# A change to a kernel

A Trainium2 kernel in Tile. Each change is traced through the code before it is run; then its result is given, and at the end why.

## The inputs

From the reference program:

~~~python
D_MODEL = 1024
BATCH = 1
SEQ = 1024
DEPTH = 1
D_MIX = D_MODEL
ATT_HEADS = 8
ATT_KV_HEADS = 2
ATT_HEAD_DIM = D_MIX // 16
ATT_WIDTH = ATT_HEADS * ATT_HEAD_DIM
ATT_KV_WIDTH = ATT_KV_HEADS * ATT_HEAD_DIM
WINDOW = 128
MLSTM_HEADS = 4
MLSTM_WIDTH = D_MIX - ATT_WIDTH
MLSTM_HEAD_DIM = MLSTM_WIDTH // MLSTM_HEADS
MLSTM_CHUNK = 64
QK_CONV_WIDTH = 4
IN_COLS = ATT_WIDTH + 2 * ATT_KV_WIDTH + 4 * MLSTM_WIDTH + 2 * MLSTM_HEADS
X_HEADS = 4
X_HEAD_DIM = D_MODEL // X_HEADS
MEM_LEN = 256
D_FF = 2816
FFN_CONV_WIDTH = 3
RMS_EPS = 1e-6
NEG_BIG = -1e30
kernel_name = 'hybrid_swa_mlstm_convffn_block'
_drawn_inputs = setup_inputs
def setup_inputs(seed: int = 0) -> dict:
    key = jax.random.key(seed)
    ks = jax.random.split(key, 22)
    f32 = jnp.float32
    def nrm(k, shape, scale):
        return jax.random.normal(k, shape, f32) * scale
    def gain(k, shape):
        return 1.0 + 0.02 * jax.random.normal(k, shape, f32)
    L = DEPTH
    f_bias = jnp.linspace(3.0, 6.0, MLSTM_HEADS, dtype=f32)
    return {
        'x': nrm(ks[0], (BATCH, SEQ, D_MODEL), 1.0),
        'mem': nrm(ks[1], (BATCH, MEM_LEN, D_MODEL), 1.0),
        'norm_mix_g': gain(ks[2], (L, D_MODEL)),
        'w_in': nrm(ks[3], (L, D_MODEL, IN_COLS), D_MODEL ** -0.5),
        'b_gate_if': jnp.concatenate(
            [nrm(ks[4], (L, MLSTM_HEADS), 0.1),
             f_bias[None] + nrm(ks[5], (L, MLSTM_HEADS), 0.1)], axis=-1),
        'conv_qk_w': nrm(ks[6], (L, QK_CONV_WIDTH, 2 * MLSTM_WIDTH), QK_CONV_WIDTH ** -0.5),
        'conv_qk_b': nrm(ks[7], (L, 2 * MLSTM_WIDTH), 0.02),
        'attn_sinks': nrm(ks[8], (L, ATT_HEADS), 0.5),
        'w_out': nrm(ks[9], (L, D_MIX, D_MODEL), D_MIX ** -0.5),
        'norm_xattn_g': gain(ks[10], (L, D_MODEL)),
        'norm_mem_g': gain(ks[11], (L, D_MODEL)),
        'wq_x': nrm(ks[12], (L, D_MODEL, X_HEADS * X_HEAD_DIM), D_MODEL ** -0.5),
        'wkv_x': nrm(ks[13], (L, D_MODEL, 2 * X_HEADS * X_HEAD_DIM), D_MODEL ** -0.5),
        'wo_x': nrm(ks[14], (L, X_HEADS * X_HEAD_DIM, D_MODEL), D_MODEL ** -0.5),
        'norm_ffn_g': gain(ks[15], (L, D_MODEL)),
        'w_up': nrm(ks[16], (L, D_MODEL, 2 * D_FF), D_MODEL ** -0.5),
        'conv_ffn_w': nrm(ks[17], (L, FFN_CONV_WIDTH, D_FF), FFN_CONV_WIDTH ** -0.5),
        'conv_ffn_b': nrm(ks[18], (L, D_FF), 0.02),
        'w_down': nrm(ks[19], (L, D_FF, D_MODEL), D_FF ** -0.5),
        'norm_final_g': gain(ks[20], (D_MODEL,)),
    }
def setup_inputs(seed=0):
    import zlib
    import numpy as np
    out = dict(_drawn_inputs(seed))
    spreads = {}
    factors = {'norm_mix_g': 7.131,
     'conv_qk_b': 42.356,
     'attn_sinks': 39.88,
     'norm_xattn_g': 8.0,
     'norm_mem_g': 8.0,
     'norm_ffn_g': 10.735,
     'conv_ffn_b': 30.078,
     'norm_final_g': 25.684}
    for name, (base, spread) in spreads.items():
        noise = np.random.default_rng([zlib.crc32(name.encode()), seed]).standard_normal(out[name].shape)
        drawn = base * np.exp(spread * noise) if base else spread * noise
        out[name] = jnp.asarray(drawn.astype(out[name].dtype))
    for name, factor in factors.items():
        out[name] = (out[name] * factor).astype(out[name].dtype)
    return out
~~~

## The kernel

This version passes the check below. Parts that the changes do not touch are left out, as marked.

~~~python
from contextlib import ExitStack
import concourse.bass as bass
import concourse.tile as tile
from concourse import mybir
from concourse.masks import make_identity
from concourse._compat import with_exitstack
F32 = mybir.dt.float32
F32R = mybir.dt.float32r
AF = mybir.ActivationFunctionType
ALU = mybir.AluOpType
AX = mybir.AxisListType
PSUM = bass.MemoryType.PSUM
DRAM = bass.MemoryType.DRAM
P = 128
S = 1024
D = 1024
KT = D // P
NB = S // P
HALF = 512
NM = 256
FF = 2816
NFF = FF // P
EPS = 1e-6
AH = 8
HD = 64
MH = 4
MD = 128
XH = 4
SLOT = 1032
WSLOT = 1024
FGROUPS = [4, 4, 4, 4, 4, 2]
class Pinned:
    on = False
    def __init__(self, tc, eng):
        self.tc, self.eng, self.last = tc, eng, None
    def __getattr__(self, name):
        f = getattr(self.eng, name)
        def call(*a, **k):
            ins = f(*a, **k)
            if Pinned.on:
                self.tc.keep_in_program_order(ins)
                self.last = ins.ins
            return ins
        return call
# ... lines 45 to 51 left out
):
    nc = tc.nc
    V, A, G, T = [Pinned(tc, e) for e in (nc.vector, nc.scalar, nc.gpsimd, nc.tensor)]
    const = ctx.enter_context(tc.tile_pool(name="const", bufs=1))
    wpool = ctx.enter_context(tc.tile_pool(name="wpool", bufs=3))
    big = ctx.enter_context(tc.tile_pool(name="big", bufs=33, reuse_waits="tile"))
    scr = ctx.enter_context(tc.tile_pool(name="scr", bufs=1, space=DRAM))
    mm = ctx.enter_context(tc.tile_pool(name="mm", bufs=3, space=PSUM))
    sm = ctx.enter_context(tc.tile_pool(name="sm", bufs=5, space=PSUM))
    def slot(name, dt=F32, pool=None):
        return (pool or big).tile([P, SLOT], dt, tag="t", name=name)
    def full(name, dt=F32, pool=None):
        return slot(name, dt, pool)[:, :S]
    def ps_mm(name):
        return mm.tile([P, HALF], F32, tag="mm", name=name)
    def ps_sm(name):
        return sm.tile([P, HALF], F32, tag="sm", name=name)
    ident = const.tile([P, P], F32, name="ident")
    make_identity(nc, ident)
    ones = const.tile([P, P], F32, name="ones")
    V.memset(ones, 1.0)
    mhalf = const.tile([P, NB], F32, name="mhalf")
    V.memset(mhalf, -0.5)
    warm = const.tile([P, 1], F32, name="warm")
    A.activation(warm, ones[:, 0:1], AF.Square)
    gmix = const.tile([8, P], F32, name="gmix")
    A.dma_start(gmix, norm_mix_g.rearrange("o (k p) -> (o k) p", p=P))
    vec = const.tile([P, 160], F32, name="vec")
    pv = ps_sm("pvec0")
    T.transpose(pv[:, 0:8], gmix, ident[0:8, 0:8])
    V.tensor_copy(vec[:, 0:8], pv[:, 0:8])
    def col(i):
        return vec[:, i:i + 1]
    G_MIX, G_X, G_MEM, G_FFN, C_QK, B_QK, C_FF, B_FF = 0, 8, 16, 24, 32, 64, 72, 138
    def small_vectors():
        rowsA = const.tile([64, P], F32, name="rowsA")
        rowsB = const.tile([88, P], F32, name="rowsB")
        for r0, src in ((0, norm_xattn_g), (8, norm_mem_g), (16, norm_ffn_g)):
            G.dma_start(rowsA[r0:r0 + 8, :], src.rearrange("o (k p) -> (o k) p", p=P))
        G.dma_start(rowsA[24:56, :], conv_qk_w.rearrange("o t (k p) -> (o t k) p", p=P))
        G.dma_start(rowsA[56:64, :], conv_qk_b.rearrange("o (k p) -> (o k) p", p=P))
        G.dma_start(rowsB[0:66, :], conv_ffn_w.rearrange("o t (k p) -> (o t k) p", p=P))
        G.dma_start(rowsB[66:88, :], conv_ffn_b.rearrange("o (k p) -> (o k) p", p=P))
        G.dma_start(bgate, b_gate_if.partition_broadcast(P).rearrange("q o n -> q (o n)"))
        G.dma_start(sink, attn_sinks.partition_broadcast(P).rearrange("q o n -> q (o n)"))
        vec_rows.extend([rowsA, rowsB])
    vec_rows = []
    def vector_columns():
        rowsA, rowsB = vec_rows
        pv = ps_sm("pvec")
        T.transpose(pv[:, 0:64], rowsA, ident[0:64, 0:64])
        T.transpose(pv[:, 64:152], rowsB, ident[0:88, 0:88])
        V.tensor_copy(vec[:, 8:160], pv[:, 0:152])
        V.tensor_scalar(nsink, sink, -1.0, None, op0=ALU.mult)
    bgate = const.tile([P, 8], F32, name="bgate")
    sink = const.tile([P, 8], F32, name="sink")
    nsink = const.tile([P, 8], F32, name="nsink")
    wi = [0]
    def load_w(views, width):
        wi[0] += 1
        raw = wpool.tile([P, WSLOT], F32, tag="raw", name=f"raw{wi[0]}")
        hi = wpool.tile([P, WSLOT], F32R, tag="ws", name=f"whi{wi[0]}", bufs=6)
        lo = wpool.tile([P, WSLOT], F32R, tag="ws", name=f"wlo{wi[0]}", bufs=6)
        for fn, src in views:
# ... lines 116 to 122 left out
        return hi, lo
    def w_cols(w, c0, n, k0=0, kn=KT):
        src = w[k0 * P:(k0 + kn) * P, c0:c0 + n].rearrange("(k p) c -> p k c", p=P)
        hi, lo = load_w([(lambda t: t.rearrange("p (k c) -> p k c", k=kn), src)], kn * n)
        return [t[:, :kn * n].rearrange("p (k c) -> p k c", k=kn) for t in (hi, lo)]
    def three(ps, whi, wlo, ahi, alo, first, last, wstat=True):
        if wstat:
            T.matmul(ps, lhsT=whi, rhs=ahi, start=first, stop=False)
            T.matmul(ps, lhsT=whi, rhs=alo, start=False, stop=False)
            T.matmul(ps, lhsT=wlo, rhs=ahi, start=False, stop=last)
        else:
            T.matmul(ps, lhsT=ahi, rhs=whi, start=first, stop=False)
            T.matmul(ps, lhsT=ahi, rhs=wlo, start=False, stop=False)
            T.matmul(ps, lhsT=alo, rhs=whi, start=False, stop=last)
    def dense_T(w, act, name, n=S, order=None, mid=None):
        whi, wlo = w
        res = []
# ... lines 140 to 150 left out
    def split_psum(ps, hi, lo, scale=None):
        if scale is None:
            A.copy(hi, ps)
            V.tensor_tensor(lo, ps, hi.bitcast(F32), op=ALU.subtract)
        else:
            A.activation(hi, ps, AF.Copy, scale=scale)
            V.scalar_tensor_tensor(lo, ps, scale, hi.bitcast(F32), op0=ALU.mult, op1=ALU.subtract)
    def split_full(src, name):
        hi, lo = full(name + "h", F32R), full(name + "l", F32R)
        A.copy(hi, src)
        V.tensor_tensor(lo, src, hi.bitcast(F32), op=ALU.subtract)
        return hi, lo
    def rstd_of(dst, src):
        G.tensor_scalar(dst, src, 1.0 / D, EPS, op0=ALU.mult, op1=ALU.add)
        n = dst.shape[1]
        G.tensor_tensor(dst, dst, mhalf[:, 0:1].broadcast_to([P, n]) if n > NB else mhalf[:, :n], op=ALU.pow)
    x2d = x[0]
    xT_d = scr.tile([KT, P, S], F32, name="xT_d")
    x1_d = scr.tile([KT, P, S], F32, name="x1_d")
    x2_d = scr.tile([S, D], F32, name="x2_d")
    hid_d = scr.tile([NFF, P, S], F32, name="hid_d")
    gate_d = scr.tile([8, S], F32, name="gate_d")
    r1 = const.tile([P, NB], F32, name="r1")
    hT = [(full(f"hh{k}", F32R), full(f"hl{k}", F32R)) for k in range(KT)]
    ssq = const.tile([P, NB], F32, name="ssq")
# ... lines 176 to 179 left out
    def load_x(hf):
        for i in range(hf * 4, hf * 4 + 4):
            nc.sync.dma_start(xn[i], x2d[i * P:(i + 1) * P, :])
    Pinned.on = True
# ... lines 184 to 193 left out
    def squares(hf):
        for i in range(hf * 4, hf * 4 + 4):
            A.activation(junk, xn[i], AF.Square, accum_out=ssq[:, i:i + 1])
        hs = slice(hf * 4, hf * 4 + 4)
        rstd_of(r1[:, hs], ssq[:, hs])
    def transposed(hf, k):
        sl = slice(hf * HALF, (hf + 1) * HALF)
# ... lines 201 to 203 left out
        hi, lo = hT[k][0][:, sl], hT[k][1][:, sl]
        if k % 2 == 0:
            t = wpool.tile([P, WSLOT], F32, tag="ws", name=f"xs{hf}_{k}", bufs=6)
# ... lines 207 to 231 left out
    gat = const.tile([P, NB, 8], F32, name="gat")
    va = [None] * MH
    sg = [None] * MH
    def value_tile(h):
        va[h] = slot(f"va{h}")[:, :NB * 129].rearrange("p (c d) -> p c d", c=NB)
        V.memset(va[h][:, :, 128:129], 1.0)
    for h in (0, 1):
        value_tile(h)
    def first_values(i):
        ps = ps_mm(f"pvg{i}")
        sl = slice(i * P, (i + 1) * P)
        for k in range(KT):
            whi, wlo = vparts[k // 2]
            three(ps[:, 0:392], whi[:, k % 2, :], wlo[:, k % 2, :], hT[k][0][:, sl], hT[k][1][:, sl],
                  k == 0, k == KT - 1, wstat=False)
        for h in (0, 1):
            A.activation(va[h][:, i, 0:128], ps[:, h * P:(h + 1) * P], AF.Copy, scale=r1[:, i:i + 1])
        V.tensor_scalar(vs[:, i, :], ps[:, 256:384], r1[:, i:i + 1], None, op0=ALU.mult)
        V.scalar_tensor_tensor(gat[:, i, :], ps[:, 384:392], r1[:, i:i + 1], bgate,
                               op0=ALU.mult, op1=ALU.add)
# ... lines 252 to 257 left out
    Pinned.on = False
    for i in range(4, NB):
        first_values(i)
    def broadcast_r(r, name):
        dst = full(name)
        for h0 in range(2):
            pr = ps_sm(f"p{name}{h0}")
            for i in range(4):
                dg = const.tile([P, P], F32, tag="dg", name=f"dg{name}{h0}_{i}", bufs=2)
                V.tensor_scalar(dg, ident, r[:, h0 * 4 + i:h0 * 4 + i + 1], None, op0=ALU.mult)
                T.matmul(pr[:, i * P:(i + 1) * P], lhsT=ones, rhs=dg, start=True, stop=True)
            V.tensor_copy(dst[:, h0 * HALF:(h0 + 1) * HALF], pr)
        return dst
# ... lines 271 to 273 left out
    with ExitStack() as actx:
        ap = actx.enter_context(tc.tile_pool(name="ap", bufs=1, reuse_waits="tile"))
        fg = const.tile([P, NB, 4], F32, name="fg")
        V.tensor_copy(fg, gat[:, :, 4:8])
        e = const.tile([P, NB, 4], F32, name="e")
        V.scalar_tensor_tensor(e, fg, -1.0, fg, op0=ALU.mult, op1=ALU.max)
        A.activation(e, e, AF.Exp, scale=-1.0)
        z = const.tile([P, NB, 4], F32, name="z")
        V.tensor_scalar(z, e, 2.0, None, op0=ALU.add)
        V.reciprocal(z, z)
        V.tensor_tensor(z, z, e, op=ALU.mult)
        z2 = const.tile([P, NB, 4], F32, name="z2")
        V.tensor_tensor(z2, z, z, op=ALU.mult)
        pl = const.tile([P, NB, 4], F32, name="pl")
# ... lines 288 to 290 left out
        V.scalar_tensor_tensor(pl, pl, 1.0, z, op0=ALU.add, op1=ALU.mult)
        V.tensor_scalar(fg, fg, 0.0, None, op0=ALU.min)
# ... lines 293 to 295 left out
        for dst, src in ((iT, lambda i: gat[:, i, 0:4]), (lfT, lambda i: fg[:, i, :])):
# ... lines 297 to 302 left out
        V.tensor_tensor_scan(mrun, lfT, iT, 0.0, op0=ALU.add, op1=ALU.max)
# ... lines 304 to 307 left out
        V.tensor_tensor_scan(bcum, rst, lfT, 0.0, op0=ALU.mult, op1=ALU.add)
        gA = full("gA")[0:4, :]
        V.tensor_tensor(gA, bcum, mrun, op=ALU.subtract)
        G.dma_start(gate_d[0:4, :], gA)
        gB = full("gB")[0:4, :]
        V.tensor_tensor(gB, iT, bcum, op=ALU.subtract)
        mprev = const.tile([4, NB], F32, name="mprev")
# ... lines 315 to 321 left out
        A.activation(mrun, mrun, AF.Exp, scale=-1.0)
        tok = const.tile([P, 2, NB, 4], F32, name="tok")
        pg = ps_sm("pgt")
        for j, src in enumerate((gB, mrun)):
# ... lines 326 to 330 left out
        for h in range(MH):
# ... lines 332 to 371 left out
            W = abc.rearrange("p (c t) -> p c t", t=P)
# ... lines 373 to 379 left out
            C = None
            for hf in range(2):
# ... lines 382 to 386 left out
                sc = ap.tile([P, HALF], F32, tag="w2", name=f"sc{h}_{hf}", bufs=8)
# ... lines 388 to 393 left out
                kt = ap.tile([P, HALF], F32, tag="w2", name=f"kt{h}_{hf}", bufs=8)
# ... lines 395 to 399 left out
                for ci in range(4):
# ... lines 401 to 407 left out
                    if c < NB - 1:
                        pu = pn[:, 256:385]
                        T.matmul(pu, lhsT=kt[:, cs], rhs=va[h][:, c, :], start=True, stop=True)
                        Cn = ap.tile([P, 129], F32, tag="C", name=f"C{h}_{c}", bufs=3)
# ... lines 412 to 416 left out
                        C = Cn
                    dn = ap.tile([P, 1], F32, tag="dn", name=f"dn{h}_{c}", bufs=4)
# ... lines 419 to 422 left out
                    ho = ap.tile([P, P], F32, tag="ho", name=f"ho{h}_{c}", bufs=3)
# ... lines 424 to 428 left out
        for ps, h0, nn in dense_T(w_cols(win, 512, P), hT, "pk"):
# ... lines 430 to 438 left out
        bias8 = ap.tile([P, AH, 2 * P], F32, name="bias8")
        dist = full("dist")[:, :2 * P]
        G.iota(dist, pattern=[[-1, 2 * P]], base=P, channel_multiplier=1,
               allow_small_or_imprecise_dtypes=True)
        for h in range(AH):
            V.tensor_scalar(bias8[:, h, :], dist, -8.0 * 2.0 ** -(h + 1), None, op0=ALU.mult)
        G.affine_select(bias8, bias8, pattern=[[0, AH], [-1, 2 * P]], compare_op=ALU.is_ge,
                        fill=-8e30, base=P, channel_multiplier=1)
        G.affine_select(bias8, bias8, pattern=[[0, AH], [1, 2 * P]], compare_op=ALU.is_ge,
                        fill=-8e30, base=-1, channel_multiplier=-1)
        held, pos = None, [None]
        for j in range(4):
# ... lines 451 to 471 left out
            def scores(n0, j=j, qT=qT, skj=skj, nskj=nskj):
                lows = [0 if n else P for n in (n0, n0 + 1)]
                tag = f"{j}_{n0}"
                st = ap.tile([P, 24], F32, tag="st", name=f"st{tag}", bufs=4)
# ... lines 476 to 478 left out
                for g in range(2):
                    gs = slice(g * HD, (g + 1) * HD)
                    pss = ps_sm(f"ps{tag}_{g}").rearrange("p (b c) -> p b c", b=2)
                    sg_ = ap.tile([P, HALF], F32, tag="w2", name=f"sS{tag}_{g}", bufs=8)
# ... lines 483 to 492 left out
                V.scalar_tensor_tensor(nm, mx, -1.0, nskj.unsqueeze(2).broadcast_to([P, 2, 2]),
                                       op0=ALU.mult, op1=ALU.min)
                V.tensor_tensor(es, nm, skj.unsqueeze(2).broadcast_to([P, 2, 2]), op=ALU.add)
                A.activation(es, es, AF.Exp)
                for g in range(2):
                    for b_ in range(2):
                        lo = lows[b_]
                        A.activation(sS[g][:, b_, lo:], sS[g][:, b_, lo:], AF.Exp, bias=nm[:, g, b_:b_ + 1],
                                     accum_out=sums[:, g, b_:b_ + 1])
                V.tensor_tensor(den, sums, es, op=ALU.add)
                V.reciprocal(rd, den)
                return lows, tag, rd, sS
            def values(n0, got, j=j):
                lows, tag, rd, sS = got
                hf = n0 // 4
                if n0 % 4 == 0:
                    pos[0] = ps_sm(f"po{j}_{hf}")
                po = pos[0]
                for g in range(2):
                    gs = slice(g * HD, (g + 1) * HD)
                    pt = ps_sm(f"pt{tag}_{g}").rearrange("p (b k c) -> p b k c", b=2, k=2)
                    pT = ap.tile([P, HALF], F32, tag="w2", name=f"pT{tag}_{g}", bufs=8)
                    pT = pT.rearrange("p (b k c) -> p b k c", b=2, k=2)
                    for b_ in range(2):
# ... lines 517 to 519 left out
                        for kc in range(lo // P, 2):
                            T.transpose(pt[:, b_, kc, :], sS[g][:, b_, kc * P:(kc + 1) * P], ident)
                    if lows[0]:
                        A.copy(pT[:, 0, 1, :], pt[:, 0, 1, :])
                        A.copy(pT[:, 1], pt[:, 1])
                    else:
                        A.copy(pT, pt)
                    for b_ in range(2):
                        n, k0 = n0 + b_, lows[b_] // P
# ... lines 529 to 531 left out
                if n0 % 4 == 2:
                    sl = slice(hf * HALF, (hf + 1) * HALF)
                    if j < 3:
                        V.tensor_copy(cat[j][:, sl], po)
                        if hf and j == 2:
                            cat[j] = split_full(cat[j], f"c{j}")
                    else:
                        split_psum(po, cat[j][0][:, sl], cat[j][1][:, sl])
            for n0 in range(0, NB, 2):
                got = scores(n0)
                if held is not None:
                    held()
                held = lambda n0=n0, got=got, f=values: f(n0, got)
        held()
    ectx = ctx.enter_context(ExitStack())
    ep = ectx.enter_context(tc.tile_pool(name="ep", bufs=6, reuse_waits="tile"))
# ... lines 548 to 550 left out
    for i in range(2):
        t = full(f"mn{i}", pool=ep)
        nc.sync.dma_start(t, mem[0][i * P:(i + 1) * P, :])
        sq = full(f"msq{i}", pool=ep)
        rm = const.tile([P, 1], F32, name=f"rm{i}")
        A.activation(sq, t, AF.Square, accum_out=rm)
        rstd_of(rm, rm)
        A.activation(t, t, AF.Copy, scale=rm)
        mn.append(t)
    for k in range(KT):
        pt = ps_sm(f"ptm{k}")
        for i in range(2):
            T.transpose(pt[:, i * P:(i + 1) * P], mn[i][:, k * P:(k + 1) * P], ident)
        split_psum(pt[:, 0:NM], hm[k // 4][:, k % 4, :], hm[2 + k // 4][:, k % 4, :], col(G_MEM + k))
    hmk = [(hm[k // 4][:, k % 4, :], hm[2 + k // 4][:, k % 4, :]) for k in range(KT)]
    def split_gain(src, name, gain):
        hi, lo = full(name + "h", F32R), full(name + "l", F32R)
        for h0 in range(0, S, HALF):
            sl = slice(h0, h0 + HALF)
            split_psum(src[:, sl], hi[:, sl], lo[:, sl], gain)
        return hi, lo
    def residual_in(dram, ct, name, pool=None):
        t = full(name, pool=pool)
        nc.sync.dma_start(t, dram[ct])
        return t
    def square_sum(acc, src, first, eng=G):
        if first:
            A.activation(acc, src, AF.Square)
        else:
            t = full("sqt")
            w = src.shape[1]
            A.activation(t[:, :w], src, AF.Square)
            eng.tensor_tensor(acc, acc, t[:, :w], op=ALU.add)
    def rstd_cols(acc, name):
        pr = ps_sm(f"pr_{name}")
        for i in range(NB):
            T.matmul(pr[:, i:i + 1], lhsT=acc[:, i * P:(i + 1) * P], rhs=ones[:, 0:1], start=True, stop=True)
        r = const.tile([P, NB], F32, name=f"r_{name}")
        V.tensor_copy(r, pr[:, 0:NB])
        rstd_of(r, r)
        return r
    order = (4, 5, 6, 7, 0, 1, 2, 3)
    cs_ = {k: cat[k] if isinstance(cat[k], tuple) else split_full(cat[k], f"c{k}") for k in order}
    wout = w_out[0]
    sqx = full("sqx")
    hx = []
    late = []
    for ct in range(KT):
        c0 = ct * P
        views = []
        for j in range(4):
            for s_, r0 in ((0, HD * j), (HD, 256 + HD * j)):
                views.append((lambda t, j=j, s_=s_: t[s_:s_ + HD, j * P:(j + 1) * P], wout[r0:r0 + HD, c0:c0 + P]))
        views.append((lambda t: t.rearrange("p (k c) -> p k c", k=KT)[:, 4:8, :],
                      wout[512:1024, c0:c0 + P].rearrange("(k p) c -> p k c", p=P)))
        w = load_w(views, S)
        w = [t[:, :S].rearrange("p (k c) -> p k c", k=KT) for t in w]
        x1 = residual_in(xT_d, ct, f"x1_{ct}")
        for ps, h0, nn in dense_T(w, cs_, f"py{ct}", order=order):
            sl = slice(h0, h0 + nn)
            V.tensor_tensor(x1[:, sl], ps, x1[:, sl], op=ALU.add)
            square_sum(sqx[:, sl], x1[:, sl], ct == 0)
        A.dma_start(x1_d[ct], x1)
        late.append((ct, x1))
        if ct < 5 or ct == KT - 1:
            hx += [split_gain(t, f"hx{c}", col(G_X + c)) for c, t in late]
            late = []
    kx = [full(f"kx{q}", F32R).rearrange("p (t m) -> p t m", t=4) for q in range(4)]
    for ct in range(KT):
        for ps, _, nn in dense_T(w_cols(wkv, ct * P, P), hmk, f"pkx{ct}", n=NM):
            split_psum(ps, kx[ct // 4][:, ct % 4, :], kx[2 + ct // 4][:, ct % 4, :])
    vx = [full(f"vx{q}", F32R) for q in range(4)]
    for hf in range(2):
        pss = [ps_mm(f"pvx{hf}_{m}") for m in range(2)]
        for kk in range(4):
            whi, wlo = w_cols(wkv, 1024 + hf * HALF, HALF, k0=2 * kk, kn=2)
            for m in range(2):
                for k in range(2):
                    kg = 2 * kk + k
                    three(pss[m], whi[:, k, :], wlo[:, k, :], hmk[kg][0][:, m * P:(m + 1) * P],
                          hmk[kg][1][:, m * P:(m + 1) * P], kg == 0, kg == KT - 1, wstat=False)
        for m in range(2):
            split_psum(pss[m], vx[m][:, hf * HALF:(hf + 1) * HALF], vx[2 + m][:, hf * HALF:(hf + 1) * HALF])
    rx = rstd_cols(sqx, "x")
    rxs = const.tile([P, NB], F32, name="rxs")
    V.tensor_scalar(rxs, rx, 1.0 / 16.0, None, op0=ALU.mult)
    nrxs = const.tile([P, NB], F32, name="nrxs")
    V.tensor_scalar(nrxs, rx, -1.0 / 16.0, None, op0=ALU.mult)
    oT = []
    held, at = None, [None]
    with tc.tile_pool(name="xp", bufs=3, reuse_waits="tile") as xp:
        for h in range(XH):
            qx = []
            for s_ in range(2):
                ct = 2 * h + s_
                hi, lo = full(f"qxh{ct}", F32R), full(f"qxl{ct}", F32R)
                for ps, h0, nn in dense_T(w_cols(wq_x[0], ct * P, P), hx, f"pqx{ct}"):
                    split_psum(ps, hi[:, h0:h0 + nn], lo[:, h0:h0 + nn])
                qx.append((hi, lo))
            if h < XH - 1:
                o2 = [full(f"ox{h}_{d}", pool=ep) for d in range(2)]
            else:
                for c in range(4):
                    oT[c] = split_full(oT[c], f"o{c}")
                o2 = [(full(f"o{2 * h + d}h", F32R), full(f"o{2 * h + d}l", F32R)) for d in range(2)]
            def scores(i0, h=h, qx=qx):
                tag = f"x{h}_{i0}"
                pss = ps_sm(f"ps{tag}").rearrange("p (i m) -> p i m", i=2)
                st = xp.tile([P, 8], F32, tag="st", name=f"st{tag}", bufs=4)
                mx, nm, sums, rd = [st[:, 2 * q:2 * q + 2] for q in range(4)]
                sS = xp.tile([P, 2, NM], F32, tag="sS", name=f"sS{tag}", bufs=3)
                for ii in range(2):
                    sl = slice((i0 + ii) * P, (i0 + ii + 1) * P)
                    for s_ in range(2):
                        ct = 2 * h + s_
                        three(pss[:, ii, :], kx[ct // 4][:, ct % 4, :], kx[2 + ct // 4][:, ct % 4, :],
                              qx[s_][0][:, sl], qx[s_][1][:, sl], s_ == 0, s_ == 1, wstat=False)
                V.tensor_reduce(mx, pss, axis=AX.X, op=ALU.max)
                V.tensor_tensor(nm, mx, nrxs[:, i0:i0 + 2], op=ALU.mult)
                for ii in range(2):
                    A.activation(sS[:, ii, :], pss[:, ii, :], AF.Exp, bias=nm[:, ii:ii + 1],
                                 scale=rxs[:, i0 + ii:i0 + ii + 1], accum_out=sums[:, ii:ii + 1])
                V.reciprocal(rd, sums)
                for ii in range(2):
                    V.tensor_scalar(sS[:, ii, :], sS[:, ii, :], rd[:, ii:ii + 1], None, op0=ALU.mult)
                return tag, sS
            def values(i0, got, h=h, o2=o2):
                tag, sS = got
# ... lines 679 to 681 left out
                ath, atl = at[0]
                pt = ps_sm(f"pt{tag}").rearrange("p (m i t) -> p m i t", m=2, i=2)
                for m in range(2):
                    for ii in range(2):
                        T.transpose(pt[:, m, ii, :], sS[:, ii, m * P:(m + 1) * P], ident)
                sl = slice((i0 % 4) * P, (i0 % 4 + 2) * P)
                split_psum(pt.rearrange("p m i t -> p m (i t)"), ath[:, :, sl], atl[:, :, sl])
                if i0 % 4 == 2:
                    for d in range(2):
                        po = ps_sm(f"pox{h}_{hf}_{d}")
                        ds_ = slice((2 * h + d) * P, (2 * h + d + 1) * P)
                        for m in range(2):
                            three(po, vx[m][:, ds_], vx[2 + m][:, ds_], ath[:, m, :], atl[:, m, :], m == 0, m == 1)
                        sl = slice(hf * HALF, (hf + 1) * HALF)
                        if h < XH - 1:
                            A.copy(o2[d][:, sl], po)
                        else:
                            split_psum(po, o2[d][0][:, sl], o2[d][1][:, sl])
                    if hf and h == XH - 2:
                        for d in range(2):
                            oT[2 * h + d] = split_full(oT[2 * h + d], f"o{2 * h + d}")
            for i0 in range(0, NB, 2):
                got = scores(i0)
                if held is not None:
                    held()
                held = lambda i0=i0, got=got, f=values: f(i0, got)
            oT += o2
        held()
    os_ = oT
    ectx.close()
    cp = ctx.enter_context(tc.tile_pool(name="cp", bufs=8, reuse_waits="tile"))
    wup, wdn = w_up[0], w_down[0]
    def pair(name, pool=None):
        return full(name, pool=pool).rearrange("p (q t) -> p q t", q=2)
    turn = [0]
    def split_block(src, name):
        t = full(name, F32R)
        hi, lo = t[:, 0:HALF], t[:, HALF:S]
        A.copy(hi, src)
        turn[0] += 1
        (G if turn[0] % 2 else V).tensor_tensor(lo, src, hi.bitcast(F32), op=ALU.subtract)
        return hi, lo
    acts = {n: [None] * 4 for n in ("B11", "B21", "B22", "T1", "T2", "T3", "T4")}
    banks = [0]
    class Up:
        def __init__(self, f):
            self.f = f
            self.w = {}
            self.c1 = wpool.tile([P, WSLOT], F32, tag="raw", name=f"c1_{f}")
            self.load(self.c1, f * P)
        def load(self, t, c0):
            nc.sync.dma_start(t.rearrange("p (k c) -> p k c", k=KT),
                              wup[:, c0:c0 + P].rearrange("(k p) c -> p k c", p=P))
        def split(self, w, act):
            t = wpool.tile([P, WSLOT], F32R, tag="ws", name=f"w{self.f}_{act}", bufs=6)
            hi, lo = t[:, 0:HALF], t[:, HALF:S]
            A.copy(hi, w)
            G.tensor_tensor(lo, w, hi.bitcast(F32), op=ALU.subtract)
            self.w[act] = hi, lo
        def product(self, act):
            banks[0] += 1
            ps = (ps_mm if banks[0] % 8 < 3 else ps_sm)(f"pu{self.f}_{act}")
            hi, lo = self.w[act]
            for k in range(4):
                ks = slice(k * P, (k + 1) * P)
                three(ps, hi[:, ks], lo[:, ks], acts[act][k][0], acts[act][k][1], k == 0, k == 3)
            return ps
        def load_first(self):
            self.split(self.c1[:, 0:HALF], "B11")
            self.split(self.c1[:, HALF:S], "B21")
            if self.second is wpool:
                self.c2 = wpool.tile([P, WSLOT], F32, tag="raw", name=f"c2_{self.f}")
            else:
                self.c2 = full(f"c2_{self.f}", pool=self.second)
            self.load(self.c2, FF + self.f * P)
        def first(self, pool):
            self.p = [pair(f"p{self.f}_0", pool)]
            self.u = full(f"fu{self.f}", pool=pool)
            p1 = self.p[0][:, 0, :]
            A.copy(p1, self.product("B11"))
            V.tensor_tensor(self.u[:, 0:HALF], self.product("B21"), p1, op=ALU.add)
        def sums(self, s12, s34):
            a11, a12 = self.c1[:, 0:HALF], self.c1[:, HALF:S]
            a21, a22 = self.c2[:, 0:HALF], self.c2[:, HALF:S]
            s1, s2, s3, s4 = s12[:, 0, :], s12[:, 1, :], s34[:, 0, :], s34[:, 1, :]
            V.tensor_tensor(s1, a21, a22, op=ALU.add)
            V.tensor_tensor(s2, s1, a11, op=ALU.subtract)
            V.tensor_tensor(s4, a12, s2, op=ALU.subtract)
            V.tensor_tensor(s3, a11, a21, op=ALU.subtract)
            self.s = {"T1": s1, "T2": s2, "B22": s4, "T3": s3, "T4": a22}
        def step(self, act):
            if act not in self.w:
                self.split(self.s[act], act)
            ps = self.product(act)
            p1, u2 = [self.p[0][:, q, :] for q in range(2)]
            if act == "T1":
                self.p5 = ps
                return
            if act == "T2":
                V.tensor_tensor(u2, ps, p1, op=ALU.add)
                self.p.append(pair(f"p{self.f}_1", cp))
            u4, c22 = [self.p[1][:, q, :] for q in range(2)]
            if act == "T2":
                V.tensor_tensor(u4, self.p5, u2, op=ALU.add)
            if act == "B22":
                V.tensor_tensor(self.u[:, HALF:S], ps, u4, op=ALU.add)
            if act == "T3":
                V.tensor_tensor(c22, ps, u4, op=ALU.add)
                V.tensor_tensor(u2, ps, u2, op=ALU.add)
            if act == "T4":
                V.tensor_tensor(u4, ps, u2, op=ALU.add)
                self.end()
        def end(self):
            f, u = self.f, self.u
            acc = full(f"fa{f}", pool=cp)
            A.activation(acc, u, AF.Identity, scale=col(C_FF + 2 * NFF + f), bias=col(B_FF + f))
            for d in (1, 2):
                V.scalar_tensor_tensor(acc[:, d:], u[:, :S - d], col(C_FF + (2 - d) * NFF + f), acc[:, d:],
                                       op0=ALU.mult, op1=ALU.add)
            A.activation(acc, acc, AF.Silu)
            G.tensor_tensor(acc, acc, self.p[1].rearrange("p q t -> p (q t)"), op=ALU.mult)
            nc.sync.dma_start(hid_d[f], acc)
    Up.second = cp
    ups = []
    xps = [[], []]
    for hf in range(2):
        sl = slice(hf * HALF, (hf + 1) * HALF)
        nrm = pair(f"nrm{hf}")
        sqf, rfb = nrm[:, 0, :], nrm[:, 1, :]
        for k in range(4):
            xq = pair(f"x2_{hf}_{k}", cp)
            nc.sync.dma_start(xq, x1_d.rearrange("(q k) p t -> k p q t", q=2)[k][:, :, sl])
            st = full(f"x2s{hf}_{k}").rearrange("p (q c) -> p q c", q=2)
            for q in range(2):
                ct = k + 4 * q
                whi, wlo = w_cols(wo_x[0], ct * P, P)
                ps = ps_mm(f"pyx{hf}_{ct}")
                for kk in range(KT):
                    three(ps, whi[:, kk, :], wlo[:, kk, :], os_[kk][0][:, sl], os_[kk][1][:, sl],
                          kk == 0, kk == KT - 1)
                V.tensor_tensor(xq[:, q, :], ps, xq[:, q, :], op=ALU.add)
                square_sum(sqf, xq[:, q, :], ct == 0, V if ct == KT - 1 else G)
                pt = ps_sm(f"ptn{hf}_{k}_{q}")
                for i in range(4):
                    T.transpose(pt[:, i * P:(i + 1) * P], xq[:, q, i * P:(i + 1) * P], ident)
                A.copy(st[:, q, :], pt)
                nc.sync.dma_start(x2_d[sl, ct * P:(ct + 1) * P].rearrange("(i p) c -> p i c", p=P),
                                  st[:, q, :].rearrange("p (i c) -> p i c", c=P))
            xps[hf].append(xq)
        if hf:
            for f in range(2):
                Up.second = (wpool, big)[f]
                ups.append(Up(f))
                ups[f].load_first()
            ups[0].sums(pair("s0_0"), pair("s0_1"))
            ups[0].split(ups[0].s["T1"], "T1")
            Up.second = cp
        pr = ps_sm(f"prf{hf}")
        for i in range(4):
            T.matmul(pr[:, i:i + 1], lhsT=sqf[:, i * P:(i + 1) * P], rhs=ones[:, 0:1], start=True, stop=True)
        rf = const.tile([P, 4], F32, name=f"rf{hf}")
        V.tensor_copy(rf, pr[:, 0:4])
        rstd_of(rf, rf)
        prb = ps_sm(f"prfb{hf}")
        for i in range(4):
            dg = const.tile([P, P], F32, tag="dg", name=f"dgf{hf}_{i}", bufs=2)
            V.tensor_scalar(dg, ident, rf[:, i:i + 1], None, op0=ALU.mult)
            T.matmul(prb[:, i * P:(i + 1) * P], lhsT=ones, rhs=dg, start=True, stop=True)
        V.tensor_copy(rfb, prb)
        def normed(k, q):
            t = xps[hf][k][:, q, :]
            V.scalar_tensor_tensor(t, t, col(G_FFN + k + 4 * q), rfb, op0=ALU.mult, op1=ALU.mult)
            return t
        if hf == 0:
            for q, n in ((0, "B11"), (1, "B21")):
                for k in range(4):
                    acts[n][k] = split_block(normed(k, q), f"{n}_{k}")
    for f in range(2):
        ups[f].first(big)
    b1, b2 = [[xps[0][k][:, q, :] for k in range(4)] for q in range(2)]
    for k in range(4):
        V.tensor_tensor(b1[k], normed(k, 0), b1[k], op=ALU.subtract)
        acts["T1"][k] = split_block(b1[k], f"T1_{k}")
    ups[0].step("T1")
    for k in range(4):
        V.tensor_tensor(b1[k], normed(k, 1), b1[k], op=ALU.subtract)
        acts["T2"][k] = split_block(b1[k], f"T2_{k}")
    ups[0].step("T2")
    for k in range(4):
        acts["B22"][k] = split_block(xps[1][k][:, 1, :], f"B22_{k}")
    ups[0].step("B22")
    for k in range(4):
        t = xps[1][k][:, 0, :]
        G.tensor_tensor(t, xps[1][k][:, 1, :], t, op=ALU.subtract)
        acts["T3"][k] = split_block(t, f"T3_{k}")
    ups[0].step("T3")
    for k in range(4):
        G.tensor_tensor(b2[k], b2[k], b1[k], op=ALU.subtract)
        acts["T4"][k] = split_block(b2[k], f"T4_{k}")
    ups[0].step("T4")
    for f in range(1, NFF):
        ups[f].sums(pair(f"s{f}_0"), pair(f"s{f}_1"))
        for act in ("T1", "T2", "B22", "T3", "T4"):
            ups[f].step(act)
        if f < NFF - 1:
            ups.append(Up(f + 1))
            ups[f + 1].load_first()
            ups[f + 1].first(cp)
    xr_ = []
    f0 = 0
    for gi, gn in enumerate(FGROUPS):
        last = gi == len(FGROUPS) - 1
        cur = []
        for f in range(f0, f0 + gn):
            t = full(f"hid{f}", pool=cp)
            nc.sync.dma_start(t, hid_d[f])
            hi, lo = full(f"fh{f}", F32R), full(f"fl{f}", F32R)
            A.copy(hi, t)
            V.tensor_tensor(lo, t, hi.bitcast(F32), op=ALU.subtract)
            cur.append((hi, lo))
        if gi == 0:
            for i in range(NB):
                xr_.append(full(f"x2n{i}"))
                nc.sync.dma_start(xr_[i], x2_d[i * P:(i + 1) * P, :])
        def down_weights(h):
            return [w_cols(wdn, h * HALF, HALF, k0=f0 + k, kn=2) for k in range(0, gn, 2)]
        def down(i, h, ws):
            ps = ps_mm(f"pd{gi}_{i}_{h}")
            sl, cs = slice(i * P, (i + 1) * P), slice(h * HALF, (h + 1) * HALF)
            for k in range(gn):
                whi, wlo = ws[k // 2]
                three(ps, whi[:, k % 2, :], wlo[:, k % 2, :], cur[k][0][:, sl], cur[k][1][:, sl],
                      k == 0, k == gn - 1, wstat=False)
            V.tensor_tensor(xr_[i][:, cs], ps, xr_[i][:, cs], op=ALU.add)
        if not last:
            for h in range(2):
                ws = down_weights(h)
                for i in range(NB):
                    down(i, h, ws)
        else:
# ... lines 922 to 927 left out
            for i in range(NB):
                down(i, 1, ws)
                ot = full(f"ot{i}", pool=cp)
                r3 = const.tile([P, 1], F32, name=f"r3_{i}", tag="r3", bufs=3)
                A.activation(ot, xr_[i], AF.Square, accum_out=r3)
                rstd_of(r3, r3)
                V.scalar_tensor_tensor(ot, xr_[i], r3, gfb, op0=ALU.mult, op1=ALU.mult)
                nc.sync.dma_start(out[0][i * P:(i + 1) * P, :], ot)
        f0 += gn
_INS = ['x', 'mem', 'norm_mix_g', 'w_in', 'b_gate_if', 'conv_qk_w', 'conv_qk_b', 'attn_sinks', 'w_out',
        'norm_xattn_g', 'norm_mem_g', 'wq_x', 'wkv_x', 'wo_x', 'norm_ffn_g', 'w_up', 'conv_ffn_w',
        'conv_ffn_b', 'w_down', 'norm_final_g']
_OUTS = [((1, 1024, 1024), 'float32')]
def kernel(**inputs):
# ... lines 942 to 945 left out
    from concourse.bass_utils import run_bass_kernel_spmd as _run
    nc = _bacc.Bacc("TRN2", target_bir_lowering=False, num_devices=1)
    arrays, args = {}, []
    for name in _INS:
        a = _np.ascontiguousarray(inputs[name])
        arrays[f"in_{name}_dram"] = a
        args.append(nc.dram_tensor(f"in_{name}_dram", a.shape, _mybir.dt.from_np(a.dtype), kind="ExternalInput").ap())
    for i, (shape, dtype) in enumerate(_OUTS):
        dt = _mybir.dt.from_np(_np.dtype(dtype))
        args.append(nc.dram_tensor(f"out_{i}_dram", shape, dt, kind="ExternalOutput").ap())
    with _tile.TileContext(nc) as tc:
        kernel_body(tc, *args)
    r = _run(nc, [arrays], core_ids=[0])
    got = tuple(r.results[0][f"out_{i}_dram"] for i in range(len(_OUTS)))
    return got[0]
~~~

## The check

Each version is built for the chip and then run in the instruction-level simulator with its race detector on. The run must end, and the outputs must be finite and agree with the reference within bounds. A version can fail by a data race, a semaphore race, a deadlock, NaN or inf, wrong values, a read of memory that it has not written, or a refusal by the build. The simulator fills memory that was never written with NaN and refuses most reads of bytes that still belong to an earlier tile. Tile gives a tile its slot at its first write; tiles of one tag take their slots in the order in which the code first writes them, while other ready work may be reordered; a deadlock over slots is found when the kernel is built. The race detector takes semaphore waits and drains, with what follows from them, as order. Queue order serves between TensorE's matmuls and transposes, except in the row-tile case below; on another engine it does not order a compute instruction's write after an earlier compute instruction's read, whatever the distance. It also counts as data races, when nothing orders them, two engines on one PSUM bank and 32-partition quadrant, reads included; two matmuls from different row tiles of one tiling mode into one bank and quadrant; and two Pool instructions in which different Q7 cores both read or both write the same 16 partitions, the cores being counted from each operand's start partition. A wait on an engine's compute instruction covers its earlier compute instructions. Most reads of SBUF or PSUM bytes last written under another tensor's name are refused, padding included.

## Change 1, to the kernel above

~~~diff
--- before.py
+++ after.py
@@ -714,12 +714,12 @@
     def pair(name, pool=None):
         return full(name, pool=pool).rearrange("p (q t) -> p q t", q=2)
     turn = [0]
-    def split_block(src, name):
+    def split_block(src, name, eng=None):
         t = full(name, F32R)
         hi, lo = t[:, 0:HALF], t[:, HALF:S]
         A.copy(hi, src)
         turn[0] += 1
-        (G if turn[0] % 2 else V).tensor_tensor(lo, src, hi.bitcast(F32), op=ALU.subtract)
+        (eng or (G if turn[0] % 2 else V)).tensor_tensor(lo, src, hi.bitcast(F32), op=ALU.subtract)
         return hi, lo
     acts = {n: [None] * 4 for n in ("B11", "B21", "B22", "T1", "T2", "T3", "T4")}
     banks = [0]
@@ -727,7 +727,10 @@
         def __init__(self, f):
             self.f = f
             self.w = {}
-            self.c1 = wpool.tile([P, WSLOT], F32, tag="raw", name=f"c1_{f}")
+            if self.second is wpool:
+                self.c1 = wpool.tile([P, WSLOT], F32, tag="raw", name=f"c1_{f}")
+            else:
+                self.c1 = full(f"c1_{f}", pool=self.second)
             self.load(self.c1, f * P)
         def load(self, t, c0):
             nc.sync.dma_start(t.rearrange("p (k c) -> p k c", k=KT),
@@ -746,20 +749,28 @@
                 ks = slice(k * P, (k + 1) * P)
                 three(ps, hi[:, ks], lo[:, ks], acts[act][k][0], acts[act][k][1], k == 0, k == 3)
             return ps
-        def load_first(self):
+        def split_first(self):
             self.split(self.c1[:, 0:HALF], "B11")
             self.split(self.c1[:, HALF:S], "B21")
+        def load_second(self):
             if self.second is wpool:
                 self.c2 = wpool.tile([P, WSLOT], F32, tag="raw", name=f"c2_{self.f}")
             else:
                 self.c2 = full(f"c2_{self.f}", pool=self.second)
             self.load(self.c2, FF + self.f * P)
         def first(self, pool):
+            self.space(pool)
+            self.ps = self.product("B11")
+            self.keep_first()
+            self.ps = self.product("B21")
+            self.add_second()
+        def space(self, pool):
             self.p = [pair(f"p{self.f}_0", pool)]
             self.u = full(f"fu{self.f}", pool=pool)
-            p1 = self.p[0][:, 0, :]
-            A.copy(p1, self.product("B11"))
-            V.tensor_tensor(self.u[:, 0:HALF], self.product("B21"), p1, op=ALU.add)
+        def keep_first(self):
+            A.copy(self.p[0][:, 0, :], self.ps)
+        def add_second(self):
+            V.tensor_tensor(self.u[:, 0:HALF], self.ps, self.p[0][:, 0, :], op=ALU.add)
         def sums(self, s12, s34):
             a11, a12 = self.c1[:, 0:HALF], self.c1[:, HALF:S]
             a21, a22 = self.c2[:, 0:HALF], self.c2[:, HALF:S]
@@ -779,7 +790,7 @@
                 return
             if act == "T2":
                 V.tensor_tensor(u2, ps, p1, op=ALU.add)
-                self.p.append(pair(f"p{self.f}_1", cp))
+                self.p.append(pair(f"p{self.f}_1", big if self.f < 3 else cp))
             u4, c22 = [self.p[1][:, q, :] for q in range(2)]
             if act == "T2":
                 V.tensor_tensor(u4, self.p5, u2, op=ALU.add)
@@ -801,92 +812,143 @@
             A.activation(acc, acc, AF.Silu)
             G.tensor_tensor(acc, acc, self.p[1].rearrange("p q t -> p (q t)"), op=ALU.mult)
             nc.sync.dma_start(hid_d[f], acc)
-    Up.second = cp
     ups = []
     xps = [[], []]
+    rbs = []
+    def normed(hf, k, q):
+        t = xps[hf][k][:, q, :]
+        V.scalar_tensor_tensor(t, t, col(G_FFN + k + 4 * q), rbs[hf], op0=ALU.mult, op1=ALU.mult)
+        return t
+    def rms_sums(hf, sqf):
+        pr = ps_sm(f"prf{hf}")
+        for i in range(4):
+            T.matmul(pr[:, i:i + 1], lhsT=sqf[:, i * P:(i + 1) * P], rhs=ones[:, 0:1], start=True, stop=True)
+        rf = const.tile([P, 4], F32, name=f"rf{hf}")
+        V.tensor_copy(rf, pr[:, 0:4])
+        rstd_of(rf, rf)
+        return rf
+    def rms_rows(hf, rf):
+        dg = full(f"dgf{hf}")
+        prb = ps_sm(f"prfb{hf}")
+        for i in range(4):
+            sl = slice(i * P, (i + 1) * P)
+            V.tensor_scalar(dg[:, sl], ident, rf[:, i:i + 1], None, op0=ALU.mult)
+            T.matmul(prb[:, sl], lhsT=ones, rhs=dg[:, sl], start=True, stop=True)
+        rbs.append(dg[:, HALF:S])
+        V.tensor_copy(rbs[hf], prb)
     for hf in range(2):
         sl = slice(hf * HALF, (hf + 1) * HALF)
-        nrm = pair(f"nrm{hf}")
-        sqf, rfb = nrm[:, 0, :], nrm[:, 1, :]
+        sqf = full(f"sqf{hf}")[:, :HALF]
         for k in range(4):
             xq = pair(f"x2_{hf}_{k}", cp)
+            xps[hf].append(xq)
             nc.sync.dma_start(xq, x1_d.rearrange("(q k) p t -> k p q t", q=2)[k][:, :, sl])
             st = full(f"x2s{hf}_{k}").rearrange("p (q c) -> p q c", q=2)
             for q in range(2):
                 ct = k + 4 * q
                 whi, wlo = w_cols(wo_x[0], ct * P, P)
+                last = hf == 1 and ct == KT - 1
+                if last:
+                    Pinned.on = True
+                    for u in ups:
+                        u.split_first()
                 ps = ps_mm(f"pyx{hf}_{ct}")
                 for kk in range(KT):
                     three(ps, whi[:, kk, :], wlo[:, kk, :], os_[kk][0][:, sl], os_[kk][1][:, sl],
                           kk == 0, kk == KT - 1)
                 V.tensor_tensor(xq[:, q, :], ps, xq[:, q, :], op=ALU.add)
-                square_sum(sqf, xq[:, q, :], ct == 0, V if ct == KT - 1 else G)
+                square_sum(sqf, xq[:, q, :], ct == 0, V if hf or ct == KT - 1 else G)
+                if last:
+                    ups[0].space(big)
+                    ups[0].split(ups[0].s["T1"], "T1")
+                    ups[0].ps = ups[0].product("B11")
                 pt = ps_sm(f"ptn{hf}_{k}_{q}")
                 for i in range(4):
                     T.transpose(pt[:, i * P:(i + 1) * P], xq[:, q, i * P:(i + 1) * P], ident)
                 A.copy(st[:, q, :], pt)
                 nc.sync.dma_start(x2_d[sl, ct * P:(ct + 1) * P].rearrange("(i p) c -> p i c", p=P),
                                   st[:, q, :].rearrange("p (i c) -> p i c", c=P))
-            xps[hf].append(xq)
-        if hf:
-            for f in range(2):
-                Up.second = (wpool, big)[f]
-                ups.append(Up(f))
-                ups[f].load_first()
-            ups[0].sums(pair("s0_0"), pair("s0_1"))
-            ups[0].split(ups[0].s["T1"], "T1")
-            Up.second = cp
-        pr = ps_sm(f"prf{hf}")
-        for i in range(4):
-            T.matmul(pr[:, i:i + 1], lhsT=sqf[:, i * P:(i + 1) * P], rhs=ones[:, 0:1], start=True, stop=True)
-        rf = const.tile([P, 4], F32, name=f"rf{hf}")
-        V.tensor_copy(rf, pr[:, 0:4])
-        rstd_of(rf, rf)
-        prb = ps_sm(f"prfb{hf}")
-        for i in range(4):
-            dg = const.tile([P, P], F32, tag="dg", name=f"dgf{hf}_{i}", bufs=2)
-            V.tensor_scalar(dg, ident, rf[:, i:i + 1], None, op0=ALU.mult)
-            T.matmul(prb[:, i * P:(i + 1) * P], lhsT=ones, rhs=dg, start=True, stop=True)
-        V.tensor_copy(rfb, prb)
-        def normed(k, q):
-            t = xps[hf][k][:, q, :]
-            V.scalar_tensor_tensor(t, t, col(G_FFN + k + 4 * q), rfb, op0=ALU.mult, op1=ALU.mult)
-            return t
+            if hf and k == 2:
+                Up.second = big
+                for f in range(2):
+                    ups.append(Up(f))
+                    ups[f].load_second()
+                    ups[f].sums(pair(f"s{f}_0"), pair(f"s{f}_1"))
+                Up.second = wpool
+        rf = rms_sums(hf, sqf)
         if hf == 0:
+            rms_rows(hf, rf)
             for q, n in ((0, "B11"), (1, "B21")):
                 for k in range(4):
-                    acts[n][k] = split_block(normed(k, q), f"{n}_{k}")
-    for f in range(2):
-        ups[f].first(big)
+                    acts[n][k] = split_block(normed(hf, k, q), f"{n}_{k}")
+    u0, u1 = ups
+    u2 = Up(2)
+    u2.load_second()
+    ups.append(u2)
+    u0.keep_first()
+    u1.split(u1.s["T1"], "T1")
+    u0.ps = u0.product("B21")
+    rms_rows(1, rf)
+    u2.split(u2.c1[:, 0:HALF], "B11")
+    u1.space(big)
+    u1.ps = u1.product("B11")
+    u1.keep_first()
+    u2.split(u2.c1[:, HALF:S], "B21")
+    u1.ps = u1.product("B21")
+    u2.space(big)
+    u2.ps = u2.product("B11")
+    for u in (u0, u1):
+        u.split(u.s["T2"], "T2")
     b1, b2 = [[xps[0][k][:, q, :] for k in range(4)] for q in range(2)]
     for k in range(4):
-        V.tensor_tensor(b1[k], normed(k, 0), b1[k], op=ALU.subtract)
-        acts["T1"][k] = split_block(b1[k], f"T1_{k}")
-    ups[0].step("T1")
+        V.tensor_tensor(b1[k], normed(1, k, 0), b1[k], op=ALU.subtract)
+        acts["T1"][k] = split_block(b1[k], f"T1_{k}", V)
+        if k == 0:
+            u0.add_second()
+        if k == 2:
+            u1.add_second()
+    u2.keep_first()
+    u2.ps = u2.product("B21")
+    def both(act):
+        for u in (u0, u1):
+            u.step(act)
+    both("T1")
+    for act in ("B22", "T3"):
+        for u in (u0, u1):
+            u.split(u.s[act], act)
     for k in range(4):
-        V.tensor_tensor(b1[k], normed(k, 1), b1[k], op=ALU.subtract)
-        acts["T2"][k] = split_block(b1[k], f"T2_{k}")
-    ups[0].step("T2")
+        V.tensor_tensor(b1[k], normed(1, k, 1), b1[k], op=ALU.subtract)
+        acts["T2"][k] = split_block(b1[k], f"T2_{k}", V)
+        if k == 0:
+            u2.add_second()
+    both("T2")
+    for u in (u0, u1):
+        u.split(u.s["T4"], "T4")
     for k in range(4):
-        acts["B22"][k] = split_block(xps[1][k][:, 1, :], f"B22_{k}")
-    ups[0].step("B22")
+        acts["B22"][k] = split_block(xps[1][k][:, 1, :], f"B22_{k}", G)
     for k in range(4):
         t = xps[1][k][:, 0, :]
-        G.tensor_tensor(t, xps[1][k][:, 1, :], t, op=ALU.subtract)
+        V.tensor_tensor(t, xps[1][k][:, 1, :], t, op=ALU.subtract)
         acts["T3"][k] = split_block(t, f"T3_{k}")
-    ups[0].step("T3")
+    both("B22")
     for k in range(4):
-        G.tensor_tensor(b2[k], b2[k], b1[k], op=ALU.subtract)
+        V.tensor_tensor(b2[k], b2[k], b1[k], op=ALU.subtract)
         acts["T4"][k] = split_block(b2[k], f"T4_{k}")
-    ups[0].step("T4")
-    for f in range(1, NFF):
+    both("T3")
+    both("T4")
+    Pinned.on = False
+    def following():
+        u = Up(len(ups))
+        ups.append(u)
+        u.split_first()
+        u.load_second()
+        u.first(cp)
+    for f in range(2, NFF):
         ups[f].sums(pair(f"s{f}_0"), pair(f"s{f}_1"))
         for act in ("T1", "T2", "B22", "T3", "T4"):
             ups[f].step(act)
         if f < NFF - 1:
-            ups.append(Up(f + 1))
-            ups[f + 1].load_first()
-            ups[f + 1].first(cp)
+            following()
     xr_ = []
     f0 = 0
     for gi, gn in enumerate(FGROUPS):
~~~

### Trace

1. The diff, hunk by hunk.
 - `split_block` gains `eng`, which chooses Pool or Vector for the low half. Its tile is still `full(name, F32R)`, tag "t" of `big`.
 - `Up.__init__`: `c1` comes from `wpool` tag "raw" when `second is wpool`, else from `self.second`.
 - `load_first` becomes `split_first` (two "ws" tiles) and `load_second` (`c2`).
 - `first` is cut into `space`, `keep_first` and `add_second`, with `self.ps` holding a PSUM tile between them.
 - `step`: the second pair comes from `big if self.f < 3 else cp`.
 - `rms_sums` and `rms_rows` are new, and `normed` now takes `hf`. `dgf{hf}` and `sqf{hf}` are `big` tiles that replace `nrm{hf}` and the "dg" tiles.
 - Half loop: `c1`, `c2` and both sum pairs of units 0 and 1 come from `big` after k == 2. Pinning starts at ct 7 of half 1.
 - Units 0 and 1 then step together, unit 2 runs its first products in between, and the later units go through `following`.

2. Names and indices. At `last` (hf 1, k 3, q 1, ct 7), `ups` already has two units, made after k 2, and `sums` has set `s`. `space` precedes every `keep_first`: u0 at ct 7, u1 before its B11 product, u2 likewise. `rms_rows(1, rf)` appends entry 1 of `rbs` before `normed(1, ...)`. `dg[:, HALF:S]` is written by `V.tensor_copy(rbs[hf], prb)` under the tile's own name before it is read. No read precedes its writer.

3. Do the six "ws" slots suffice in pinned order? The sequence is whi7, wlo7, u0B11, u0B21, u1B11, u1B21, u0T1, u1T1, u2B11, u2B21, u0T2, u1T2, u0B22, u1B22, u0T3, u1T3, u0T4, u1T4. Each later tile needs a slot of an earlier one that is finished:
 - u0T1 needs the ct 7 product, which is earlier on TensorE.
 - u2B11 and u2B21 need u0's two products, both earlier.
 - u0T2 and u1T2 need u1's two products, both earlier.
 - u0B22 and u1B22 need u2's two products, and u0T3 and u1T3 need `both("T1")`, all earlier.
 - u0T4 and u1T4 need `both("T2")`, also earlier.
 The tag closes with no cycle.

4. Tag "raw", 3 slots. Unit 2 holds c1 and c2. Unit 3 takes the third slot for c1, and its c2 waits for c1_2, whose last reader is `sums` of unit 2, earlier in the code. `following()` for unit 3 comes after unit 2's T4. This closes too.

5. `cp`, 8 slots. `x2_{hf}_{k}` fills all eight. The first later `cp` tile is `fa0` in `end()`, under `both("T4")`. The last readers of the eight are the T3 and T4 splits, placed before `both("T3")`. They drain in time.

6. `big`, 33 slots, while the last out-projection runs. Held: `os_` 16, B11 and B21 blocks 8, `sqf1` 1, and c1, c2, s_0, s_1 of two units 8, which makes 33. Does `sqt` of ct 3 then block? It is a 34th tile. The c1 tiles are released after `split_first`, which waits only for the "ws" slots of ct 6 and ct 3. The 16 `os_` tiles are released after the `pyx1_7` matmuls, which need weights, a `mm` bank, `os_` and, since they are pinned, the ct 3 transposes before them; these need no new `big` tile. The bank is released by the `V.tensor_tensor` onto `xq`, a `cp` tile. The wait therefore ends.

7. `big` in the stepped phase. The dictionary `acts` has seven names of four blocks, so 28 tiles. Every later unit multiplies with all of them, so none is released before unit 21 is done.
 As a cross-check, in the version before the change, at T4_3: 28 blocks, p0_0, fu0, p1_0 and fu1 make 32, and `c2_1` (from `(wpool, big)[1]`) makes 33. The sum pairs of unit 0 were already split, and its second pair lay in `cp`. That is exactly `bufs=33`, so the counting method agrees with the passing code.

8. The same count after the change, at the loop that makes the T4 blocks.
 - Blocks already written: B11, B21, T1, T2, B22, T3, so 24.
 - First pairs: `u0.space(big)`, `u1.space(big)` and `u2.space(big)` give p0_0, p1_0, p2_0, so 3. Step T4 still reads `u2` out of p0_0 and p1_0. Unit 2 has not stepped at all.
 - `fu0`, `fu1`, `fu2`, so 3. Each is written by `add_second` before this point and read by its unit's `end()`.
 - Second pairs p0_1 and p1_1, by `big if self.f < 3 else cp`, so 2. They are written in `both("T2")` and read in `end()`.
 This gives 24 + 8 = 32. The s pairs, c2_0 and c2_1 can all be free, since every split from them, T4 included, stands earlier. `dgf1` and `sqf1` can be free as well. This is the most favourable total.

9. T4_0 takes slot 33. T4_1 is the 34th tile. Can anything give it a slot? Going through the 33: the blocks wait for the products of later units. fu0, p0_0 and p0_1 wait for `ups[0].step("T4")`, whose `product` loops `for k in range(4)` over `acts["T4"][k]` and so needs T4_1. Unit 1's three are the same. Unit 2's two wait for its own steps, which need `acts["T4"]` as well. So each holder depends on T4_1.

10. Could reordering help? The products of `step("T3")` could run before T4_1, but the step releases no `big` tile: it reads and writes p_0 and p_1, which T4 still needs. Could unit 2's tiles come later than T4_1? Tiles of one tag are first written in code order. p2_0 and fu2 are written by `u2.keep_first()` and `u2.add_second()`, both before T4_1, and the phase is pinned. Even without unit 2's two tiles, 28 + 6 = 34 still exceeds 33. The left-out lines hold no part of these tiles; the pool size is printed as `bufs=33` and the diff does not alter it.

11. Remaining places. `V.tensor_tensor` for T3 and T4 has SBUF operands starting at partition 0, which is legal. `split_block(..., G)` reads SBUF only, so Pool touches no PSUM. PSUM held in `self.ps`: from u0's B11 to `add_second` only a few banks are open among 3 + 5, and T1 holds two more as `p5`. The exact `mm`/`sm` rotation is not followed further, since a failure found there would be over slots too.

12. Weighing. The "ws", "raw" and `cp` tags close. The `big` tag needs 36 live tiles when the last T4 block is written and has 33; the cycle closes at T4_1 on every schedule. Slot cycles are found when the kernel is built, before any value or race can show. The forecast is a deadlock over the slots of `big`.

Verdict before the run: it deadlocks (chance of passing: 3 in 100).

### Result

The version deadlocked.

~~~text
DeadlockException: Deadlock detected!
Tile c2_3_7408 (needed by I-7409, InstDMACopy from kernel.py::736) is waiting for a slot of tag 'raw' of pool 'wpool' (bufs=3); all of that tag's slots are held by c1_2_6935, c1_3_7400, c2_2_6937.
Tile T4_1_7217 (needed by I-7218, InstTensorCopy from kernel.py::39) is waiting for a slot of tag 't' of pool 'big' (bufs=33); all of that tag's slots are held by B11_0_6498, B11_1_6502, B11_2_6506, B11_3_6510, B21_0_6514, B21_1_6518, B21_2_6522, B21_3_6526, B22_0_7156, B22_1_7159, B22_2_7162, B22_3_7165, T1_0_7025, T1_1_7031, T1_2_7036, T1_3_7042, T2_0_7099, T2_1_7105, T2_2_7110, T2_3_7115, T3_0_7169, T3_1_7173, T3_2_7177, T3_3_7181, T4_0_7213, fu0_6902, fu1_6971, fu2_7003, p0_0_6901, p0_1_7132, p1_0_6970, p1_1_7148, p2_0_7002.
If the tiles on a line above must be live at the same time, raise bufs= for their tag or give some of them another tag.
  line 1018, in kernel: with _tile.TileContext(nc) as tc:
~~~

## Trying a fix

Steps 8 and 9 found it: the message's 33 holders in `big` are 24 blocks, T4_0 and eight tiles of units 0 to 2, with T4_1 waiting. The `raw` line follows from it: c1_2 and c2_2 await `sums`, whose pairs need `big`. Three tiles must move; `x2_1_*` leave `cp` room.

~~~diff
--- before.py
+++ after.py
@@ -715,6 +715,6 @@
         return full(name, pool=pool).rearrange("p (q t) -> p q t", q=2)
     turn = [0]
-    def split_block(src, name, eng=None):
-        t = full(name, F32R)
+    def split_block(src, name, eng=None, pool=None):
+        t = full(name, F32R, pool)
         hi, lo = t[:, 0:HALF], t[:, HALF:S]
         A.copy(hi, src)
@@ -934,5 +934,5 @@
     for k in range(4):
         V.tensor_tensor(b2[k], b2[k], b1[k], op=ALU.subtract)
-        acts["T4"][k] = split_block(b2[k], f"T4_{k}")
+        acts["T4"][k] = split_block(b2[k], f"T4_{k}", pool=cp if k else big)
     both("T3")
     both("T4")
~~~

`big` peaks at 25 blocks plus eight tiles, exactly 33. T4_1 to T4_3 take `cp` slots of `x2_1_*`, whose last readers, the T3 splits, stand earlier on every pinned engine. Five `cp` slots remain; a later unit needs four: first pair, `fu`, second pair and `fa`. No space is added. The risk is a fault in the later steps that the deadlock hid, such as a PSUM wait or a race. Chance of passing: 85 in 100.

The patched version passed the check.

The run confirms that three T4 blocks in `cp` close the slot cycle, and that no second fault in PSUM or in the order was hidden behind it; it was not run on a chip. It cures the fault for the check. T4_1 to T4_3 keep their slots until unit 21's T4 product, so the later units share five `cp` slots instead of eight. "Three tiles must move" is too strong: an order of the units that keeps three fewer tiles of `big` live at the T4 blocks would also close the count.

## Why change 1 failed

A slot is free only after its tile's last access, for the tiles here a read, so a tag must hold all tiles that the code needs live together. The blocks of `acts` outlive each unit, and a unit's partial results last until its T4 product has read all four T4 blocks. Before the change unit 0 finished alone: its second pair lay in `cp`, and unit 2 had not begun.

On a chip. The build stops while the instructions are being ordered, so no program exists and nothing reaches a chip.

The trace in hindsight. Steps 7 to 10 decided it, with the count of 24 + 8 + T4_0 = 33 and T4_1 as the tile without a slot.

Step 7 is false in one side remark: "none is released before unit 21 is done". The B11 and B21 blocks have their last reader in unit 21's `first`, and the T1 to T3 blocks in its earlier steps, so they go before its end. The count at T4_1 does not change.

Step 4 found no cycle in "raw" by itself. The message's c2_3 line fits that as a knock-on, though the trace did not foresee it.

Step 11 left the PSUM rotation unfollowed; the patched version, with the same product order, passed and settles that doubt.

To carry over. When several units are interleaved so that their partial results live in a pool together with blocks kept for the whole loop, count the live tiles of that tag at the last kept block, and check that some holder can end without the tile being waited for.
